# A change to a kernel

A Trainium2 kernel in raw Bass. Each change is traced through the code before it is run; then its result is given, and at the end why.

## The inputs

From the reference program:

~~~python
D_MODEL = 1024
BATCH = 1
SEQ = 512
DEPTH = 1
HEAD_DIM = 64
SSD_HEADS = 16
SSD_GROUPS = 2
SSD_STATE = 128
SSD_CONV = 4
SSD_CHUNK = 128
SSD_WIDTH = SSD_HEADS * HEAD_DIM
SSD_BC_WIDTH = SSD_GROUPS * SSD_STATE
SSD_XBC_WIDTH = SSD_WIDTH + 2 * SSD_BC_WIDTH
FOX_HEADS = 16
FOX_WIDTH = FOX_HEADS * HEAD_DIM
Q_BLOCK = 128
MIX_WIDTH = SSD_WIDTH + FOX_WIDTH
D_FF = 2816
FFN_CONV = 3
NORM_EPS = 1e-6
Z_END = SSD_WIDTH
XBC_END = Z_END + SSD_XBC_WIDTH
DT_END = XBC_END + SSD_HEADS
Q_END = DT_END + FOX_WIDTH
K_END = Q_END + FOX_WIDTH
V_END = K_END + FOX_WIDTH
IN_COLS = V_END + FOX_HEADS
PLE_DIM = 256
EPS = 1e-6
RET_HEADS = 4
RET_DK = 128
RET_DV = 128
RET_CHUNK = 128
SWA_HEADS = 8
SWA_KV_HEADS = 2
SWA_GROUP = SWA_HEADS // SWA_KV_HEADS
SWA_HD = 64
WINDOW = 128
N_GROUPS = 4
EXPERTS_PER_GROUP = 8
N_EXPERTS = N_GROUPS * EXPERTS_PER_GROUP
EXPERT_FF = 256
TOP_K = 2
RET_QK = RET_HEADS * RET_DK
RET_V = RET_HEADS * RET_DV
SWA_Q = SWA_HEADS * SWA_HD
def setup_inputs(seed=0):
    out = dict(first_inputs(seed))
    for name, value in second_inputs(seed + 1).items():
        if name != "x":
            out[name + "_2"] = value
    return out
def setup_inputs(seed=0):
    import zlib
    import numpy as np
    out = dict(_drawn_inputs(seed))
    spreads = {}
    factors = {'fox_q_norm_w': 6.348,
     'fox_k_norm_w': 5.681,
     'ffn_conv_b': 2.714,
     'mix_norm_g_2': 3.065,
     'ret_gn_g_2': 5.331,
     'ret_gn_b_2': 5.211,
     'q_norm_g_2': 8.0,
     'k_norm_g_2': 6.74,
     'attn_sinks_2': 115.165,
     'ffn_norm_g_2': 2.806,
     'b_router_group_2': 18.085,
     'b_router_expert_2': 6.475,
     'ple_gate_norm_g_2': 38.424,
     'ple_norm_g_2': 125.081}
    for name, (base, spread) in spreads.items():
        noise = np.random.default_rng([zlib.crc32(name.encode()), seed]).standard_normal(out[name].shape)
        drawn = base * np.exp(spread * noise) if base else spread * noise
        out[name] = jnp.asarray(drawn.astype(out[name].dtype))
    for name, factor in factors.items():
        out[name] = (out[name] * factor).astype(out[name].dtype)
    return out
~~~

## The kernel

This version passes the check below. Parts that the changes do not touch are left out, as marked.

~~~python
from contextlib import ExitStack
import numpy as np
import concourse.bass as bass
from concourse import mybir
F32 = mybir.dt.float32
F32R = mybir.dt.float32r
BF16 = mybir.dt.bfloat16
I32 = mybir.dt.int32
ALU = mybir.AluOpType
ACT = mybir.ActivationFunctionType
AX = mybir.AxisListType
P = 128
S = 512
T = S // P
D = 1024
DC = D // P
EPS = 1e-6
# ... lines 18 to 28 left out
TILES = NE + 2 * S // P - 1
RING = 8
# ... lines 31 to 43 left out
FIRST, UNITS = {}, {}
_at = 0
for _name, _n in PLAN:
    FIRST[_name], UNITS[_name] = _at, _n
    _at += _n
NU = _at
MOE_AT = FIRST["moe"]
XU = TILES * 8
# ... lines 52 to 61 left out
class Chain:
    def __init__(self, eng, sem):
        self.eng, self.sem, self.n = eng, sem, 0
    def mark(self, ins):
        self.n += 1
        ins.then_inc(self.sem, 1)
        return self.n
    def wait(self, n=None):
        self.eng.wait_ge(self.sem, self.n if n is None else n)
    def link(self, ins):
        self.mark(ins)
        self.wait()
def bass_two_blocks(nc, x, cst_d, rows_d, mats_d, bias_d, ident_d, identb_d, maskT_d, maskL_d, rb_d, tri_d,
                    pT_d, wstream, wexp, out):
    ctx = ExitStack()
    with ctx:
        def sem(name):
            return ctx.enter_context(nc.semaphore(name))
        base = 16512
        def at(name, shape, dt, off):
            return nc.alloc_sbuf_tensor_at(name, shape, dt, offset=base + int(off * 1024))
        ctx.enter_context(nc.sbuf_tensor("slab", [P, (229344 - 16512) // 4 - 32], F32))
        X = at("X", [P, T, D], F32, 0)
        raw = at("raw", [P, RING, 512], F32, 16)
        hi = at("hi", [P, RING, 512], F32R, 32)
        lo = at("lo", [P, RING, 512], F32R, 48)
        cst = at("cst", [P, NCST], F32, 64)
        ident = at("ident", [P, P], F32, 65.375)
# ... lines 90 to 92 left out
        small = at("small", [P, 128], F32, 66.625)
        assert NCST * 4 <= 1.375 * 1024
        A = 67.25
# ... lines 96 to 105 left out
        rows = at("rows", [P, 7, S], F32, A + 92)
# ... lines 107 to 169 left out
        gs = [at(f"gs{b}", [P, 4, S], F32, A + o) for b, o in enumerate((32, 48))]
        t1 = at("t1", [P, 4, S], F32, A + 64)
        t2 = at("t2", [P, 4, S], F32, A + 72)
        MTh = at("MTh", [P, DC, S], F32R, A)
# ... lines 174 to 180 stand in the diff
        XE = at("XE", [P, 2, D], F32, A + 24)
        LgT = at("LgT", [36, S], F32, A + 100)
        slot1 = at("slot1", [P, 2 * T, P], F32, A + 100)
# ... lines 184 to 197 left out
        YG = at("YG", [P, 8, D], F32, A)
        pTf = at("pTf", [P, 2, S], F32, A + 133.1875)
        pTh = at("pTh", [P, 2, S], F32R, A + 108)
        pTl = at("pTl", [P, 2, S], F32R, A + 112)
        ple = at("ple", [P, T, D], F32, A + 32)
        psq = at("psq", [P, 2 * T, 512], F32, A + 64)
        prow = at("prow", [P, D], F32, A + 96)
# ... lines 205 to 210 left out
        ps = ctx.enter_context(nc.psum_tensor("ps", [P, 8, 512], F32))
        def bset(s):
            return ps[:, 4 * s:4 * s + 4, :]
        x_loaded, misc_loaded = [sem(f"x_loaded{t}") for t in range(T)], sem("misc_loaded")
        raw_full = [sem(f"raw_full{i}") for i in range(RING)]
        hi_ready, lo_ready, unit_used = sem("hi_ready"), sem("lo_ready"), sem("unit_used")
        act_c, dve_c, pool_c = sem("act_c"), sem("dve_c"), sem("pool_c")
        n_ss, n_ms, n_rstd, n_xn, n_tr, n_hi, ht_lo = [sem(s) for s in "n_ss n_ms n_rstd n_xn n_tr n_hi ht_lo".split()]
        cvA, cvD, xbc_ready, z_done = [sem(s) for s in "cvA cvD xbc_ready z_done".split()]
        dtf_v, dtf_e, dtf_s, dtf_l, dtf_cs, dte_a, dte_d, tok_mm, tok_ready, ddg, dec_mm = [
            sem(s) for s in ("dtf_v dtf_e dtf_s dtf_l dtf_cs dte_a dte_d tok_mm tok_ready "
                             "ddg dec_mm").split()]
        xs_tr, xs_ready, cb_mm, cb_ready, xdw, st_mm, st_ready, dcy, sc_ready, yd_mm, yo_mm, y_done = [
            sem(s) for s in ("xs_tr xs_ready cb_mm cb_ready xdw st_mm st_ready dcy sc_ready yd_mm yo_mm "
                             "y_done").split()]
        mix_tr, mix_hi, mix_lo = [sem(s) for s in "mix_tr mix_hi mix_lo".split()]
        qkv_copied, qk_ss, qk_ln, qk_n, qk_tr = [
            sem(s) for s in "qkv_copied qk_ss qk_ln qk_n qk_tr".split()]
        fx_qk, fx_nm, fx_exp, fx_pn, fx_t, fx_pA, fx_pD, fx_pv, fx_hi, fx_lo = [
            sem(s) for s in "fx_qk fx_nm fx_exp fx_pn fx_t fx_pA fx_pD fx_pv fx_hi fx_lo".split()]
        x_res = sem("x_res")
        fc_st, fcb_full = sem("fc_st"), [sem(f"fcb_full{i}") for i in range(4)]
        cum_full = [sem(f"cum_full{i}") for i in range(5)]
        ys_ss, ys_ms, ys_rs, ys_n = [sem(s) for s in "ys_ss ys_ms ys_rs ys_n".split()]
        yo_done, dec_cp, qT_done, kT_done, etok, ff_c = [
            sem(s) for s in "yo_done dec_cp qT_done kT_done etok ff_c".split()]
        ffA, ffD, ff_sg, ff_g, ff_hi, ff_lo = [sem(s) for s in "ffA ffD ff_sg ff_g ff_hi ff_lo".split()]
        b2c, mats_loaded, rq_x, rk_tr, kz_ready, ry_mm, yr_t, yr_hi, yr_lo = [
            sem(s) for s in ("b2c mats_loaded rq_x rk_tr kz_ready ry_mm yr_t "
                             "yr_hi yr_lo").split()]
        rvar, rpow, s_tr = [
            sem(s) for s in "rvar rpow s_tr".split()]
# ... lines 243 to 250 stand in the diff
        y_add = sem("y_add")
        xe_full = [sem(f"xe_full{i}") for i in range(2)]
        ye_st = [sem(f"ye_st{i}") for i in range(2)]
        dn_full = [sem(f"dn_full{i}") for i in range(2)]
        r_d, r_e, route_loaded, e_sg, p_loaded, p_hi, p_lo, ple_done, p_sg = [
            sem(s) for s in "r_d r_e route_loaded e_sg p_loaded p_hi p_lo ple_done p_sg".split()]
        prow_loaded, out_ready, out_stored = [sem(s) for s in "prow_loaded out_ready out_stored".split()]
        block_cm = nc.Block()
        block = block_cm.__enter__()
        def col(name, i=0, n=1):
            c0 = COLS[name][0] + i
            return cst[:, c0:c0 + n]
        def col_at(name, i):
            return col(name, i) if isinstance(i, int) else cst[:, bass.ds(COLS[name][0] + i, 1)]
        def act_split(act, u, n=1):
            for i in range(u, u + n):
# ... lines 267 to 276 stand in the diff
            pe.matmul(o, al, bh, start=start, stop=False)
            pe.matmul(o, ah, bl, start=False, stop=False)
            return pe.matmul(o, ah, bh, start=False, stop=stop)
        def pe_tokens(pe, u, nk, s, Lh, Ll, k0=0, ready=None, first=True, last=True):
            for c in range(nk):
                if ready is not None:
                    pe.wait_ge(ready[0], ready[1] + c + 1)
                pe.wait_ge(lo_ready, u + c + 1)
                w = (u + c) % RING
                for t in range(T):
                    mm = mm3(pe, ps[:, 4 * s + t, :], Lh[:, k0 + c, t * P:(t + 1) * P], Ll[:, k0 + c, t * P:(t + 1) * P],
                             hi[:, w, :], lo[:, w, :], first and c == 0, last and c == nk - 1)
                mm.then_inc(unit_used, 1)
        def pe_features(pe, u, nk, s, Rh, Rl, ready=None, slot=None):
            for c in range(nk):
                if ready is not None:
                    pe.wait_ge(ready[0], ready[1] + c + 1)
                pe.wait_ge(lo_ready, u + (c + 1))
                w = ((u if slot is None else slot) + c) % RING
# ... lines 296 to 298 left out
                mm.then_inc(unit_used, 1)
        def act_norm(act, n, xnb, wname):
            for t in range(T):
                if n == 0:
                    act.wait_ge(x_loaded[t], 16)
                else:
                    act.wait_ge(x_res, XRES(n, t))
                act.activation(xnb[:, t, :], X[:, t, :], ACT.Square, accum_out=small[:, t:t + 1]).then_inc(n_ss, 1)
            if n == 0:
                act.wait_ge(misc_loaded, 80)
            for c in range(DC):
                act.wait_ge(n_tr, DC * n + c + 1)
                act.activation(HTh[:, c, :], ps[:, c, :], ACT.Identity,
                               scale=col(wname, c)).then_inc(n_hi, 1)
        def norm_mean(dve, n, t):
            dve.wait_ge(n_ss, T * n + t + 1)
            dve.tensor_scalar(small[:, 4 + t:5 + t], small[:, t:t + 1], 1.0 / D, EPS, ALU.mult, ALU.add).then_inc(n_ms, 1)
        def norm_scale(dve, n, t, xnb):
            dve.wait_ge(n_rstd, T * n + t + 1)
            dve.tensor_scalar(xnb[:, t, :], X[:, t, :], small[:, 8 + t:9 + t], None, ALU.mult).then_inc(n_xn, 1)
        def norm_rest(dve, n, wname):
            for c in range(DC):
                dve.wait_ge(n_hi, DC * n + c + 1)
                dve.scalar_tensor_tensor(HTl[:, c, :], ps[:, c, :], col(wname, c), HTh[:, c, :].bitcast(F32),
                                         ALU.mult, ALU.subtract).then_inc(ht_lo, 1)
# ... lines 324 to 330 left out
        def pool_norm(pool, n):
            for t in range(T):
                pool.wait_ge(n_ms, T * n + t + 1)
                pool.tensor_tensor(small[:, 8 + t:9 + t], small[:, 4 + t:5 + t], small[:, 12:13], ALU.pow).then_inc(n_rstd, 1)
        def pe_norm(pe, n, xnb, free):
            for s_, v_ in free:
                pe.wait_ge(s_, v_)
            for t in range(T):
                pe.wait_ge(n_xn, T * n + t + 1)
                for c in range(DC):
                    tr = pe.transpose(ps[:, c, t * P:(t + 1) * P], xnb[:, t, c * P:(c + 1) * P], ident[:, :])
                    if t == T - 1:
                        tr.then_inc(n_tr, 1)
# ... lines 344 to 353 left out
        def PE_B2(pe):
            U = FIRST
            pe_norm(pe, 2, xn2, [(x_res, 16)])
            pe.wait_ge(ht_lo, 20)
            pe_features(pe, U["rq"], 8, 0, HTh, HTl, ready=(ht_lo, 16))
            pe_features(pe, U["rk"], 8, 1, HTh, HTl)
            pe.wait_ge(b2c, 4)
            pe_tokens(pe, U["rv"], 8, 0, HTh, HTl)
            pe.wait_ge(b2c, 8)
            pe_features(pe, U["rg"], 8, 1, HTh, HTl)
            pe.wait_ge(b2c, 12)
# ... lines 365 to 368 left out
            pe.wait_ge(b2c, 16)
# ... lines 370 to 398 left out
            pe.wait_ge(b2c, 20)
            for i in range(4):
                pe.wait_ge(lo_ready, U["skv"] + i + 1)
# ... lines 402 to 408 left out
                mm.then_inc(unit_used, 1)
            pe.wait_ge(b2c, 24)
# ... lines 411 to 422 left out
            pe.wait_ge(b2c, 28)
# ... lines 424 to 444 left out
            def gates(u0, u1):
                for i in range(u0, u1):
                    if i in (8, 16):
                        pe.wait_ge(b2c, 28 + i // 2)
                    u = U["gr1"] + i
                    pe.wait_ge(lo_ready, u + 1)
# ... lines 451 to 453 left out
                    mm.then_inc(unit_used, 1)
# ... lines 455 to 471 left out
            for b in range(2):
                if b:
                    pe.wait_ge(m_r, 4)
                else:
                    pe.wait_ge(b2c, 36)
# ... lines 477 to 479 left out
                else:
                    pe.wait_ge(b2c, 40)
                pe_features(pe, U[f"so{b}"], 4, 1, ysh, ysl)
            for b in range(2):
                pe.wait_ge((m_r, m_s)[b], 8)
                pe_tokens(pe, U[f"mo{b}"], 8, b, MTh, MTl, ready=(mix_lo, 2 * DC) if b == 0 else None)
            PE_MOE(pe)
        def ACT_B2(act, w, ch):
            U = FIRST
            act_norm(act, 2, xn2, "nmix2")
            def copy(dst, src, name, func=ACT.Copy, after=()):
                def piece():
                    act.wait_ge(unit_used, FIRST[name] + UNITS[name])
# ... lines 493 to 503 left out
            for h in range(RH):
                act.wait_ge(yr_t, h + 1)
                act.activation(yrh[:, h, :], ryt[:, h, :], ACT.Copy).then_inc(yr_hi, 1)
            w.beside(U["gr0"] + 8, [copy(skv[:, j, :], ps[:, j, 0:256], "skv") for j in range(4)])
            w.upto(U["gr1"] + 7)
            for c in range(4):
                act.wait_ge(s_tr, c + 1)
                act.activation(sqT[:, c, :], ps[:, 4 + c, :], ACT.Identity, scale=small[:, 19:20]).then_inc(qT_done, 1)
            def weights(h):
# ... lines 513 to 517 left out
                act.activation(sfst[:, 3, h % 2, :], sfst[:, 1, h % 2, :], ACT.Exp, bias=col("sink", h)).then_inc(fx_exp, 1)
            def transposed(h):
# ... lines 520 to 522 left out
                act.activation(sPT[:, 0:512], ps[:, 2, :], ACT.Copy).then_inc(fx_pA, 1)
            def output(h):
                act.wait_ge(fx_pv, H1 // 2 + h + 1)
                r = slice(HD * (h % 2), HD * (h % 2) + HD)
                act.activation(ysh[r, h // 2, :], ps[r, 2, :], ACT.Copy).then_inc(fx_hi, 1)
# ... lines 528 to 545 left out
            for b in range(2):
                w.upto((U["so1"], U["mo0"])[b] + 4)
                for j in range(4):
                    act.wait_ge(m_t, 4 * b + j + 1)
                    act.activation(MTh[:, 4 * b + j, :], t1[:, j, :], ACT.Copy).then_inc(mix_hi, 1)
# ... lines 551 to 553 left out
        def DVE_B2(dve, w, ch):
# ... lines 555 to 562 left out
            def rqx_h(h):
                def piece():
                    dve.wait_ge(b2c, h + 1)
                    dve.wait_ge(mats_loaded, 16)
                    dve.tensor_tensor(per_chunk(rqx[:, h, :]), per_chunk(rqT[:, h, :]),
                                      DM[:, 1, h:h + 1, :].broadcast_to([P, T, P]), ALU.mult).then_inc(rq_x, 1)
# ... lines 569 to 571 left out
            for c in range(T - 1):
                dve.wait_ge(rk_tr, c + 1)
                dve.tensor_tensor(per_chunk(kz[:, c, :]), per_chunk(ps[:, c, :]),
                                  col("zeta", 0, RH).unsqueeze(2).broadcast_to([P, RH, P]), ALU.mult).then_inc(kz_ready, 1)
            for h in range(RH):
                dve.wait_ge(cb_mm, 2 + h + 1)
                dve.tensor_tensor(per_chunk(sT[:, h, :]), per_chunk(ps[:, 4 + h, :]),
                                  DM[:, 0, h:h + 1, :].broadcast_to([P, T, P]), ALU.mult).then_inc(cb_ready, 1)
# ... lines 580 to 598 left out
            dve.tensor_scalar(rrs[:, :].unsqueeze(2), rmv[:, :, 1:2], EPS, None, ALU.add).then_inc(rvar, 1)
# ... lines 600 to 607 left out
            for h in range(RH):
                dve.wait_ge(mix_tr, DC + h + 1)
                ch.link(dve.tensor_scalar(ryt[:, h, :], ps[:, 4 + h, :], col("gng", h), col("gnb", h), ALU.mult, ALU.add))
                dve.wait_ge(b2c, 13 + h)
                dve.tensor_tensor(ryt[:, h, :], ryt[:, h, :], rg[:, h, :], ALU.mult).then_inc(yr_t, 1)
            w.upto(U["gr0"] + 4)
            for t in range(T):
                dve.wait_ge(b2c, 17 + t)
# ... lines 616 to 618 left out
            for t in range(T):
                dve.wait_ge(b2c, 21 + t)
# ... lines 621 to 624 left out
            dve.tensor_scalar(sst[:, 1, :, :], sst[:, 0, :, :], 1.0 / HD, EPS, ALU.mult, ALU.add).then_inc(qk_ss, 1)
# ... lines 626 to 634 left out
            for h in range(RH):
                dve.wait_ge(yr_hi, h + 1)
                dve.tensor_tensor(yrl[:, h, :], ryt[:, h, :], yrh[:, h, :].bitcast(F32), ALU.subtract).then_inc(yr_lo, 1)
            w.upto(U["gr1"] + 7)
            for g in range(SKV):
                dve.wait_ge(s_tr, 5 + g)
                dve.tensor_scalar(skT[:, g, :], ps[:, 4 + g, :], col("skw"), None, ALU.mult).then_inc(kT_done, 1)
# ... lines 642 to 673 left out
            def output(h):
                r = slice(HD * (h % 2), HD * (h % 2) + HD)
                dve.wait_ge(fx_hi, H1 // 2 + h + 1)
                dve.tensor_tensor(ysl[r, h // 2, :], ps[r, 2, :], ysh[r, h // 2, :].bitcast(F32),
                                  ALU.subtract).then_inc(fx_lo, 1)
# ... lines 679 to 690 left out
            def merge(b, then1, then2):
                for j in range(4):
                    dve.wait_ge(unit_used, U[f"ro{b}"] + 4)
                    if b:
                        dve.wait_ge(mix_lo, 2 * DC + 4)
                    dve.wait_ge(b2c, 36)
                    dve.tensor_tensor(t1[:, j, :], ps[:, j, :], gr[:, 4 * b + j, :], ALU.mult).then_inc(m_r, 1)
                w.upto(then1)
                for j in range(4):
                    dve.wait_ge(unit_used, U[f"so{b}"] + 4)
                    dve.wait_ge(b2c, 40)
# ... lines 702 to 704 left out
                    dve.wait_ge(m_r, 4 * b + j + 1)
                    dve.wait_ge(m_s, 4 * b + j + 1)
                    dve.tensor_tensor(t1[:, j, :], t1[:, j, :], t2[:, j, :], ALU.add).then_inc(m_t, 1)
                for j in range(4):
                    dve.wait_ge(mix_hi, 2 * DC + 4 * b + j + 1)
                    dve.tensor_tensor(MTl[:, 4 * b + j, :], t1[:, j, :], MTh[:, 4 * b + j, :].bitcast(F32),
                                      ALU.subtract).then_inc(mix_lo, 1)
                w.upto(then2)
            def residual2(name, s_, b):
                def make(t):
                    def piece():
                        dve.wait_ge(unit_used, FIRST[name] + UNITS[name])
                        dve.tensor_tensor(X[:, t, b * 512:(b + 1) * 512], X[:, t, b * 512:(b + 1) * 512],
                                          ps[:, 4 * s_ + t, :], ALU.add).then_inc(x_res, 1)
                    return piece
                return [make(t) for t in range(T)]
            merge(0, U["ro1"] + 4, U["so1"] + 4)
# ... lines 722 to 728 stand in the diff
            pool_norm(pool, 2)
            pool.wait_ge(x_res, 16)
            pool.dma_start(DM[:, :, :, :], mats_d).then_inc(mats_loaded, 16)
            pool.dma_start(pTf[:, :, :], pT_d).then_inc(p_loaded, 16)
            pool.wait_ge(rvar, 1)
            pool.tensor_tensor(rrs[:, :], rrs[:, :], small[:, 48:49].broadcast_to([P, T * RH]), ALU.pow).then_inc(rpow, 1)
# ... lines 735 to 737 left out
            pool.tensor_tensor(sst[:, 2, :, :], sst[:, 1, :, :], small[:, 48:49].unsqueeze(2).broadcast_to([P, T, 10]),
                               ALU.pow).then_inc(rpow, 1)
            POOL_MOE(pool)
        def PE_MOE(pe):
            U = FIRST
            pe_norm(pe, 3, xn3, [(x_res, 24)])
            for u in range(2):
                pe.wait_ge(lo_ready, U["wr"] + u + 1)
                w = (U["wr"] + u) % RING
                for j in range(4):
                    c = 4 * u + j
                    pe.wait_ge(ht_lo, 24 + c + 1)
                    mm = mm3(pe, ps[:, 0, :], hi[:, w, j * P:(j + 1) * P], lo[:, w, j * P:(j + 1) * P],
                             HTh[:, c, :], HTl[:, c, :], c == 0, c == DC - 1)
                mm.then_inc(unit_used, 1)
            pe.wait_ge(lg_sb, 1)
# ... lines 754 to 776 stand in the diff
                tr.then_inc(x_tr, 1)
            pe.wait_ge(xe_full[0], 16)
            turn(0)
            pe.wait_ge(b2c, 48)
            def down(m, par, loads):
                pe.wait_ge(e_hT, m + 1)
                pe.wait_ge(dn_full[par], loads)
                if not (isinstance(m, int) and m == 0):
# ... lines 785 to 791 left out
            def body(n, par, h):
                pe.wait_ge(xt_h, n + 1)
                pe.wait_ge(xt_l, n + 1)
                if not isinstance(n, int) or n >= 2:
                    pe.wait_ge(e_h, n - 1)
                for c in range(DC):
                    pe.wait_ge(lo_ready, n * 8 + (MOE_AT + c + 1))
                    w = (MOE_AT + c) % RING
                    mm3(pe, ps[:, 2 + par, :], XTh[par][:, c, :], XTl[par][:, c, :], hi[:, w, :], lo[:, w, :],
                        c == 0, c == DC - 1).then_inc(unit_used, 1)
# ... lines 802 to 823 left out
        def PE_PLE(pe):
            U = FIRST
            pe_norm(pe, 4, xn4, [(x_res, 32), (ye_a, TILES), (ye_b, TILES)])
            pe.wait_ge(ht_lo, 36)
            pe_tokens(pe, U["pg0"], 8, 0, HTh, HTl, ready=(ht_lo, 32))
            pe_tokens(pe, U["pg1"], 8, 1, HTh, HTl)
        def ACT_MOE(act, w, ch):
# ... lines 831 to 836 stand in the diff
            act.activation(R[:, 2, :, 0:4], R[:, 1, :, 0:4], ACT.Exp).then_inc(r_e, 1)
            act.wait_ge(r_d, 3)
            act.activation(R[:, 10, :, 0:1], R[:, 9, :, 0:1], ACT.Exp).then_inc(r_e, 1)
# ... lines 840 to 849 stand in the diff
                               ).then_inc(xt_h, 1)
            xt(0, 0)
            def store(m, par, stored):
# ... lines 853 to 855 left out
                act.activation(Ye[:, par, 0:512], ps[:, 6, :], ACT.Copy).then_inc(ye_a, 1)
            def body(n, par, h):
                last = isinstance(n, int) and n == TILES - 1
                first = isinstance(n, int) and n == 0
# ... lines 860 to 862 left out
                act.wait_ge(unit_used, n * 8 + (MOE_AT + 8))
# ... lines 864 to 866 left out
                if not last:
                    for c in range(6, 8):
                        split1(act, n, c)
# ... lines 870 to 875 stand in the diff
                act.wait_ge(ye_st[i], 16 * (TILES // 2 + 1 - i))
            for t in range(T):
                act.dma_start(YG[:, :, :].rearrange("p (k t) d -> p k t d", k=2)[:, :, t, :],
                              ye_d.rearrange("(k t p) d -> p k t d", k=2, t=T)[:, :, t, :]).then_inc(x_loaded[t], 16)
            ACT_PLE(act, w)
        def split1(act, n, c):
# ... lines 882 to 895 stand in the diff
                act.wait_ge(unit_used, U[f"pg{b}"] + 8)
                for t in range(T):
                    if b:
                        act.wait_ge(out_ready, t + 1)
                    act.activation(psg[:, t, :], ps[:, 4 * b + t, :], ACT.Sigmoid).then_inc(p_sg, 1)
# ... lines 901 to 911 stand in the diff
            dve.wait_ge(r_d, 1)
            def first_of(v, n, k0, idx0=36):
                m = R[:, k0, :, 0:1]
                oh = R[:, k0 + 1, :, 0:n]
                ch.link(dve.tensor_reduce(m, v, AX.X, ALU.max))
                ch.link(dve.tensor_tensor(oh, v, m.broadcast_to([P, T, n]), ALU.is_ge))
                ch.link(dve.tensor_tensor(oh, oh, rb[:, 36:36 + n].unsqueeze(1).broadcast_to([P, T, n]), ALU.mult))
                ch.link(dve.tensor_reduce(R[:, k0 + 2, :, 0:1], oh, AX.X, ALU.max))
                ch.link(dve.tensor_tensor(oh, oh, R[:, k0 + 2, :, 0:1].broadcast_to([P, T, n]), ALU.is_equal))
                return m, oh
            gmax, g1 = first_of(L[:, :, 0:4], 4, 11)
            dve.tensor_tensor(R[:, 1, :, 0:4], L[:, :, 0:4], gmax.broadcast_to([P, T, 4]), ALU.subtract).then_inc(r_d, 1)
            pg = R[:, 3, :, 0:32].rearrange("p t (g e) -> p t g e", g=NG)
            ch.link(dve.tensor_tensor(pg, L[:, :, 4:36].rearrange("p t (g e) -> p t g e", g=NG),
                                      g1.unsqueeze(3).broadcast_to([P, T, NG, EG]), ALU.mult))
# ... lines 927 to 932 left out
            dve.tensor_tensor(R[:, 9, :, 0:1], m2, m1, ALU.subtract).then_inc(r_d, 1)
# ... lines 934 to 941 left out
            for k_, o in enumerate((o1, o2)):
                for g in range(NG):
                    ins = dve.tensor_tensor(R[:, 20 + k_, :, 8 * g:8 * g + 8], o, g1[:, :, g:g + 1].broadcast_to([P, T, 8]),
# ... lines 945 to 953 stand in the diff
            cnt, ov, inc, base, one = [ovw[:, i, :] for i in range(5)]
            ch.link(dve.tensor_copy(cnt, ps[:, 1, T * NE:(T + 1) * NE]))
            ch.mark(dve.memset(one, 1.0))
# ... lines 957 to 960 left out
            ch.link(dve.tensor_tensor(base, inc, ov, ALU.subtract))
            rk, bs, ex, qq, fl, sl = [rq_w[:, i, :, :].unsqueeze(3) for i in range(6)]
            both = [P, 2, T, NE]
            for dst, v in ((rk, rank.unsqueeze(1)), (bs, base.unsqueeze(1).unsqueeze(1)),
                           (ex, rb[:, 44:76].unsqueeze(1).unsqueeze(1))):
                ch.link(dve.tensor_tensor(R[:, 17:19, :, 0:NE], R[:, 20:22, :, 0:NE], v.broadcast_to(both), ALU.mult))
# ... lines 967 to 971 left out
            ch.link(dve.tensor_tensor(bs, bs, ex, ALU.subtract))
# ... lines 973 to 975 left out
            def per_pair(i, n):
                return rq_w[:, i, :, :].rearrange("p k t -> p (k t)").unsqueeze(2).broadcast_to([P, 2 * T, n])
            def count(n):
                return rb[:, 76:76 + n].unsqueeze(1).broadcast_to([P, 2 * T, n])
# ... lines 980 to 982 left out
            dve.tensor_tensor(rowof[:, :, :, :], tile1[:, :, :].unsqueeze(2).broadcast_to([P, 2 * T, 2, TILES]),
                              which.unsqueeze(3).broadcast_to([P, 2 * T, 2, TILES]), ALU.mult).then_inc(map_ready, 1)
            w.upto(MOE_AT + 2)
            dve.wait_ge(map_mm, 1)
            dve.tensor_scalar(sidx[:, :, :].rearrange("p a n -> p (a n)"), ps[:, 2, 0:2 * TILES], float(NOROW), None,
                              ALU.add).then_inc(sidx_ready, 1)
            w.upto(MOE_AT + 8)
            ch.link(dve.tensor_tensor(eow[:, 0:7, :], rb[:, 44:51].unsqueeze(2).broadcast_to([P, 7, NE]),
                                      inc.unsqueeze(1).broadcast_to([P, 7, NE]), ALU.is_ge))
            ch.link(dve.tensor_reduce(eow[:, 7, 0:7].unsqueeze(2), eow[:, 0:7, :], AX.X, ALU.add))
            dve.tensor_scalar(eov[:, 0:7], eow[:, 7, 0:7], NE - 1.0, None, ALU.min).then_inc(eov_ready, 1)
            def xt(k_, par):
                dve.wait_ge(xt_h, k_ + 1)
# ... lines 996 to 1004 stand in the diff
                    dve.wait_ge(ye_st[par], stored)
                dve.tensor_copy(Ye[:, par, 512:1024], ps[:, 7, :]).then_inc(ye_b, 1)
            def body(n, par, h):
                last = isinstance(n, int) and n == TILES - 1
                first = isinstance(n, int) and n == 0
# ... lines 1010 to 1020 left out
                if not first:
                    store(n - 1, 1 - par, (h - 1 + par) * 16 if not isinstance(n, int) or n >= 3 else None)
                dve.wait_ge(e_tr, n + 1)
# ... lines 1024 to 1036 stand in the diff
                    if k_:
                        dve.wait_ge(x_res, 24 + 2 * t + 1)
                    dve.scalar_tensor_tensor(X[:, t, :], YG[:, k_ * T + t, :], R[:, 6, t, 2 + k_:3 + k_], X[:, t, :],
                                             ALU.mult, ALU.add).then_inc(x_res, 1)
                if t:
                    norm_mean(dve, 4, t - 1)
                    norm_scale(dve, 4, t - 1, xn4)
            norm_mean(dve, 4, T - 1)
            norm_scale(dve, 4, T - 1, xn4)
            norm_rest(dve, 4, "nple")
# ... lines 1047 to 1053 stand in the diff
                    cc = slice(b * 512, (b + 1) * 512)
                    dve.wait_ge(p_sg, 4 * b + t + 1)
                    dve.wait_ge(ple_done, T)
# ... lines 1057 to 1075 stand in the diff
            pool.wait_ge(sidx_ready, 1)
            def gather(n):
                pool.indirect_dma_start(XE[:, n % 2, :], None, xg_d,
                                        bass.IndirectOffsetOnAxis(ap=sidx[:, 0, n:n + 1], axis=0),
                                        bounds_check=S - 1, oob_is_err=False).then_inc(xe_full[n % 2], 16)
            def scatter(n):
                pool.wait_ge(ye_a, n + 1)
                pool.wait_ge(ye_b, n + 1)
                pool.indirect_dma_start(ye_d, bass.IndirectOffsetOnAxis(ap=sidx[:, 1, n:n + 1], axis=0), Ye[:, n % 2, :],
# ... lines 1085 to 1093 stand in the diff
                if n:
                    scatter(n - 1)
            scatter(TILES - 1)
            pool_norm(pool, 4)
        @block.sync
        def _(sp):
            for t in range(T):
                sp.dma_start(X[:, t, :], x[t * P:(t + 1) * P, :]).then_inc(x_loaded[t], 16)
            for c in range(RING):
                sp.dma_start(raw[:, c, :], wstream[c]).then_inc(raw_full[c], 16)
            def reload(u0, n=RING):
                for u in range(u0, u0 + n):
                    sp.wait_ge(lo_ready, u + 1 - RING)
                    sp.dma_start(raw[:, u % RING, :], wstream[u if u < MOE_AT else u - XU]).then_inc(raw_full[u % RING], 16)
            rounds = MOE_AT // RING
            with sp.Fori(1, rounds) as i:
                for c in range(RING):
                    sp.wait_ge(lo_ready, i * RING + (c + 1 - RING))
                    sp.dma_start(raw[:, c, :], wstream[bass.ds(i * RING + c, 1)].rearrange("a p n -> (a p) n")
                                 ).then_inc(raw_full[c], 16)
            reload(rounds * RING, MOE_AT - rounds * RING)
            def gate_up(n, src):
                for c in range(8):
                    u = MOE_AT + c
                    sp.wait_ge(lo_ready, n * 8 + (u + 1 - RING))
                    sp.dma_start(raw[:, u % RING, :], src[c]).then_inc(raw_full[u % RING], 16)
# ... lines 1120 to 1126 left out
            sp.wait_ge(x_res, 24)
# ... lines 1128 to 1137 left out
            sp.wait_ge(eov_ready, 1)
# ... lines 1139 to 1151 left out
        def _(pe):
# ... lines 1153 to 1155 left out
            pe.wait_ge(ht_lo, 4)
            pe_features(pe, U["xbc0"], 8, 0, HTh, HTl, ready=(ht_lo, 0))
            pe.wait_ge(ht_lo, 8)
            for u in range(2):
                pe.wait_ge(lo_ready, U["dtf"] + u + 1)
# ... lines 1161 to 1165 left out
                mm.then_inc(unit_used, 1)
# ... lines 1167 to 1390 left out
            def upto(self, n):
                if n > self.n:
                    self.one(self.eng, self.n, n - self.n)
                    self.n = n
# ... lines 1395 to 1406 left out
        def _(act):
# ... lines 1408 to 1419 left out
            def conv_x(b, m):
                def piece():
# ... lines 1422 to 1425 left out
                    act.activation(acc[:, m, :], ps[:, 4 * (b % 2) + m, :], ACT.Identity,
                                   scale=col("cw", 4 * kk + 3), bias=col("cb", kk)).then_inc(cvA, 1)
# ... lines 1428 to 1505 left out
            for g in range(2):
# ... lines 1507 to 1511 left out
                for t in range(T):
                    ins = act.activation((xw, xd)[g][:, t, :], Y1[:, t, g * 512:(g + 1) * 512], ACT.Square,
                                         accum_out=small[:, 24 + 2 * t + g:25 + 2 * t + g])
# ... lines 1515 to 1542 left out
            def weights(p, g):
                for e in range(2):
                    act.wait_ge(fx_nm, 6 * p + 2 * g + e + 1)
                    k_ = 2 * (p % 2) + e
                    for i, _o in FG[g][1]:
                        pb = Pb[k_][:, FOFF[i]:FOFF[i] + (i + 1) * P]
                        ins = act.activation(pb, pb, ACT.Exp, bias=fst[:, 0, k_, i:i + 1], scale=-1.0,
                                             accum_out=fst[:, 1, k_, i:i + 1])
# ... lines 1551 to 1583 left out
            def split8(u0):
                for c in range(RING):
                    sl = (U["up0"] + c) % RING
# ... lines 1587 to 1631 left out
        def _(dve):
# ... lines 1633 to 1818 left out
            def squares(b, t):
                def piece():
                    src = (q, k)[b // 2][:, t, (b % 2) * 512:(b % 2 + 1) * 512]
                    dve.wait_ge(qkv_copied, 4 * b + t + 1)
                    ch.wait()
                    ch.link(dve.tensor_tensor(sqr[:, t % 2, :], src, src, ALU.mult))
                    ch.mark(dve.tensor_reduce(qst[:, b // 2, t, 8 * (b % 2):8 * (b % 2) + 8],
                                              heads(sqr[:, t % 2, :]), AX.X, ALU.add))
                return piece
# ... lines 1828 to 1915 left out
            def split8(u0):
                for c in range(RING):
                    sl = (U["up0"] + c) % RING
                    dve.wait_ge(hi_ready, u0 + (c + 1))
                    dve.tensor_tensor(lo[:, sl, :], raw[:, sl, :], hi[:, sl, :].bitcast(F32), ALU.subtract
                                      ).then_inc(lo_ready, 1)
                    yield
            def post_f(b, s_, pump):
# ... lines 1924 to 1942 left out
                for m in range(2):
                    dve.wait_ge(ff_hi, b * 2 + (m + 1))
                    if isinstance(b, int):
                        dve.tensor_tensor(gl[:, 2 * b + m, :], fg[:, m, :], gh[:, 2 * b + m, :].bitcast(F32),
                                          ALU.subtract).then_inc(ff_lo, 1)
                    else:
                        dve.tensor_tensor(gl[:, bass.ds(b * 2 + m, 1), :], fg[:, m:m + 1, :],
                                          ghF[:, bass.ds(b * 2 + m, 1), :], ALU.subtract).then_inc(ff_lo, 1)
                    pump()
            ghF = gh[:, :, :].bitcast(F32)
            dve.memset(small[:, 58:59], 0.0).then_inc(ff_lo, 1)
# ... lines 1954 to 1968 left out
        def _(pool):
            pool.memset(small[:, 12:16], -0.5).then_inc(pool_c, 1)
            pool.memset(small[:, 48:56], -0.5).then_inc(pool_c, 1)
# ... lines 1972 to 1974 left out
            pool.dma_start(fc_d, rows[64:64 + H1, 2, :]).then_inc(fc_st, 16)
            pool.dma_start(cum_d, rows[0:H1, 2, :]).then_inc(fc_st, 16)
# ... lines 1977 to 1980 left out
            def load_cum(h):
                if h >= 5:
                    pool.wait_ge(dcy, h - 4)
                pool.dma_start(cum[h % 5][:, :], cum_d[h:h + 1, :].broadcast_to([P, S])).then_inc(cum_full[h % 5], 16)
# ... lines 1985 to 2015 left out
            pool.wait_ge(ys_ms, 1)
            pool.tensor_tensor(small[:, 40:48], small[:, 32:40], small[:, 48:56], ALU.pow).then_inc(ys_rs, 1)
            pool.wait_ge(dcy, H1)
            for h in range(H1):
                if h >= 4:
                    pool.wait_ge(fx_nm, 6 * ((h - 4) // 2 + 1))
                pool.dma_start(fcb[:, h % 4, :], fc_d[h:h + 1, :].broadcast_to([P, S])).then_inc(fcb_full[h % 4], 16)
# ... lines 2023 to 2065 left out
def _units(inputs):
# ... lines 2067 to 2077 left out
    for u in range(2):
        for j in range(4):
            rows = slice((4 * u + j) * P, (4 * u + j + 1) * P)
# ... lines 2081 to 2112 left out
def _arrays(inputs):
# ... lines 2114 to 2116 left out
    diff = (i - j).astype(np.float64)
    dm = np.where((diff >= 0)[:, None, :], np.exp(np.maximum(diff, 0)[:, None, :] * LOG_GAMMA[None, :, None]), 0.0) * P ** -0.5
    xi = np.broadcast_to(np.exp((np.arange(P) + 1.0)[None, :] * LOG_GAMMA[:, None])[None], (P, RH, P))
    mats = np.stack([dm, xi], axis=1).astype(np.float32)
    rel = np.arange(P)[:, None] + P - np.arange(2 * P)[None, :]
    slopes = np.exp2(-8.0 * np.arange(1, SH + 1) / SH)
    bias = np.where(((rel >= 0) & (rel < P))[:, None, :], -slopes[None, :, None] * rel[:, None, :].astype(np.float64), NEG)
    rb = np.zeros((P, NRB), np.float32)
    rb[:, 76:76 + P] = np.arange(P)
    token = np.arange(S).reshape(T, P).T
# ... lines 2127 to 2130 left out
    rb[:, 0:4] = f("b_router_group_2")[0]
    rb[:, 4:36] = f("b_router_expert_2")[0]
    rb[:, 36:44] = 8 - np.arange(8)
    rb[:, 44:76] = np.arange(32)
# ... lines 2135 to 2141 stand in the diff
        "maskL": np.where(i > j, NEG, 0.0).astype(bf16),
        "rb": rb, "tri": tri.astype(bf16),
        "pT": np.ascontiguousarray(f("p_2")[0, 0].T).reshape(2, P, S).transpose(1, 0, 2),
        "wstream": _units(inputs), "wexp": _experts(inputs),
    }
def kernel(**inputs):
# ... lines 2148 to 2151 left out
    for name, a in _arrays(inputs).items():
        a = np.ascontiguousarray(a)
        arrays[f"in_{name}"] = a
        args.append(nc.dram_tensor(f"in_{name}", a.shape, mybir.dt.from_np(a.dtype), kind="ExternalInput").ap())
    args.append(nc.dram_tensor("out_dram", (S, D), F32, kind="ExternalOutput").ap())
    bass_two_blocks(nc, *args)
    r = _run(nc, [arrays], core_ids=[0])
    return r.results[0]["out_dram"].reshape(1, S, D)
~~~

## The check

Each version is built for the chip and then run in the instruction-level simulator with its race detector on. The run must end, and the outputs must be finite and agree with the reference within bounds. A version can fail by a data race, a semaphore race, a deadlock, NaN or inf, wrong values, a read of memory that it has not written, or a refusal by the build. The simulator fills memory that was never written with NaN and refuses most reads of bytes that still belong to an earlier tile.

## Change 1, to the kernel above

~~~diff
--- before.py
+++ after.py
@@ -174,7 +174,6 @@
         MTl = at("MTl", [P, DC, S], F32R, A + 16)
         xn3 = at("xn3", [P, T, D], F32, A + 48)
         rawd = at("rawd", [P, 2, 4, 512], F32, A + 80)
-        grow = at("grow", [P, D], F32, A + 96)
         Ye = at("Ye", [P, 2, D], F32, A)
         XTh = [at(f"XTh{i}", [P, DC, P], F32R, A + o) for i, o in ((0, 8), (1, 16))]
         XTl = [at(f"XTl{i}", [P, DC, P], F32R, A + o) for i, o in ((0, 12), (1, 20))]
@@ -243,8 +242,8 @@
         sx_l = sem("sx_l")
         m_t, m_r, m_s, sbias_loaded = [
             sem(s) for s in "m_t m_r m_s sbias_loaded".split()]
-        lg_sb, lg_tr, xg_f, xg_st, mb_ready, rk_mm, map_ready, map_mm, sidx_ready, eov_ready, x_tr, xt_h, xt_l, xe_zero = [
-            sem(s) for s in ("lg_sb lg_tr xg_f xg_st mb_ready rk_mm map_ready map_mm sidx_ready eov_ready x_tr xt_h xt_l xe_zero"
+        lg_sb, lg_tr, xg_st, mb_ready, rk_mm, map_ready, map_mm, sidx_ready, eov_ready, x_tr, xt_h, xt_l, xe_zero = [
+            sem(s) for s in ("lg_sb lg_tr xg_st mb_ready rk_mm map_ready map_mm sidx_ready eov_ready x_tr xt_h xt_l xe_zero"
                              ).split()]
         e_h, e_tr, e_hT, dn_mm, ye_a, ye_b, pool_y, xw_ready = [
             sem(s) for s in "e_h e_tr e_hT dn_mm ye_a ye_b pool_y xw_ready".split()]
@@ -267,10 +266,18 @@
                 act.wait_ge(raw_full[i % RING], 16 * (i // RING + 1))
                 if i >= RING:
                     act.wait_ge(unit_used, i - RING + 1)
-                act.activation(hi[:, i % RING, :], raw[:, i % RING, :], ACT.Copy).then_inc(hi_ready, 1)
+                if MOE_AT <= i < MOE_AT + XU:
+                    act.activation(hi[:, i % RING, :], raw[:, i % RING, :], ACT.Identity,
+                                   scale=col("nffn2", (i - MOE_AT) % 8)).then_inc(hi_ready, 1)
+                else:
+                    act.activation(hi[:, i % RING, :], raw[:, i % RING, :], ACT.Copy).then_inc(hi_ready, 1)
         def dve_split(dve, u, n=1):
             for i in range(u, u + n):
                 dve.wait_ge(hi_ready, i + 1)
+                if MOE_AT <= i < MOE_AT + XU:
+                    dve.scalar_tensor_tensor(lo[:, i % RING, :], raw[:, i % RING, :], col("nffn2", (i - MOE_AT) % 8),
+                                             hi[:, i % RING, :].bitcast(F32), ALU.mult, ALU.subtract).then_inc(lo_ready, 1)
+                    continue
                 dve.tensor_tensor(lo[:, i % RING, :], raw[:, i % RING, :], hi[:, i % RING, :].bitcast(F32),
                                   ALU.subtract).then_inc(lo_ready, 1)
         def mm3(pe, o, ah, al, bh, bl, start, stop):
@@ -722,7 +729,12 @@
             merge(1, U["mo0"] + 4, U["mo0"] + 8)
             w.upto(U["mo1"] + 8)
             w.upto(U["wr"] + 2)
-            for p in residual2("mo0", 0, 0) + residual2("mo1", 1, 1):
+            for p in residual2("mo0", 0, 0):
+                p()
+            dve.wait_ge(p_hi, 1)
+            dve.tensor_tensor(pTl[:, :, :], pTf[:, :, :], pTh[:, :, :].bitcast(F32), ALU.subtract).then_inc(p_lo, 1)
+            w.upto(U["ple1"] + 2)
+            for p in residual2("mo1", 1, 1):
                 p()
             DVE_MOE(dve, w, ch)
         def POOL_B2(pool):
@@ -754,23 +766,23 @@
             for t in range(T):
                 tr = pe.transpose(ps[:, 1, t * 36:(t + 1) * 36], LgT[:, t * P:(t + 1) * P], ident[0:36, 0:36])
             tr.then_inc(lg_tr, 1)
+            pe.wait_ge(ht_lo, 32)
+            pe.wait_ge(p_lo, 1)
+            pe_tokens(pe, U["ple0"], 2, 1, pTh, pTl)
             pe.wait_ge(mb_ready, 1)
-            pe.wait_ge(route_loaded, 48)
+            pe.wait_ge(route_loaded, 32)
             for t in range(T + 1):
                 for t_ in range(min(t, T - 1) + 1):
                     mm = pe.matmul(ps[:, 1, t * NE:(t + 1) * NE], tri[:, 0 if t_ == t else 1, :], Mb[:, t_, :],
                                    start=t_ == 0, stop=t_ == min(t, T - 1))
             mm.then_inc(rk_mm, 1)
-            pe.wait_ge(ht_lo, 32)
-            pe.wait_ge(p_lo, 1)
-            pe_tokens(pe, U["ple0"], 2, 1, pTh, pTl)
+            pe.wait_ge(b2c, 44)
+            pe_tokens(pe, U["ple1"], 2, 1, pTh, pTl)
             pe.wait_ge(map_ready, 1)
             for i in range(2 * T):
                 mm = pe.matmul(ps[:, 2, 0:2 * TILES], slot1[:, i, :], rowof[:, i, :, :].rearrange("p a n -> p (a n)"),
                                start=i == 0, stop=i == 2 * T - 1)
             mm.then_inc(map_mm, 1)
-            pe.wait_ge(b2c, 44)
-            pe_tokens(pe, U["ple1"], 2, 1, pTh, pTl)
             def turn(par):
                 for c in range(DC):
                     tr = pe.transpose(ps[:, c // 4, c % 4 * P:(c % 4 + 1) * P], XE[:, par, c * P:(c + 1) * P], ident[:, :])
@@ -831,6 +843,7 @@
             act.wait_ge(x_res, 17)
             act.wait_ge(p_loaded, 16)
             act.activation(pTh[:, :, :], pTf[:, :, :], ACT.Copy).then_inc(p_hi, 1)
+            w.upto(FIRST["ple1"] + 2)
             act_norm(act, 3, xn3, "nffn2")
             w.upto(MOE_AT + 2)
             act.wait_ge(r_d, 2)
@@ -840,10 +853,13 @@
             for b in range(2):
                 act.wait_ge(unit_used, FIRST[f"ple{b}"] + 2)
                 for t in range(T):
-                    act.activation(psq[:, b * T + t, :], ps[:, 4 + t, :], ACT.Square,
-                                   accum_out=small[:, 24 + 2 * t + b:25 + 2 * t + b])
                     act.activation(ple[:, t, b * 512:(b + 1) * 512], ps[:, 4 + t, :], ACT.Copy).then_inc(b2c, 1)
                 w.upto(MOE_AT + (6, 8)[b])
+            def squares(b):
+                act.wait_ge(b2c, 48)
+                for t in range(T):
+                    act.activation(psq[:, b * T + t, :], ple[:, t, b * 512:(b + 1) * 512], ACT.Square,
+                                   accum_out=small[:, 24 + 2 * t + b:25 + 2 * t + b]).then_inc(b2c, 1)
             def xt(k_, par):
                 act.wait_ge(x_tr, k_ + 1)
                 act.activation(XTh[par][:, :, :], ps[:, 0:2, :].rearrange("p b (c r) -> p (b c) r", c=4), ACT.Copy
@@ -870,6 +886,8 @@
                     xt(n + 1, 1 - par)
                 if not first:
                     store(n - 1, 1 - par, (h - 1 + par) * 16 if not isinstance(n, int) or n >= 3 else None)
+                if isinstance(n, int) and n < 2:
+                    squares(n)
             tiles(act, body)
             store(TILES - 1, 0, (TILES // 2) * 16)
             for i in range(2):
@@ -882,14 +900,16 @@
             sl = (MOE_AT + c) % RING
             act.wait_ge(raw_full[sl], n * 16 + 16 * ((MOE_AT + c) // RING + 2))
             act.wait_ge(unit_used, n * 8 + (MOE_AT + c + 1))
-            act.activation(hi[:, sl, :], raw[:, sl, :], ACT.Copy).then_inc(hi_ready, 1)
+            act.activation(hi[:, sl, :], raw[:, sl, :], ACT.Identity, scale=col("nffn2", c)).then_inc(hi_ready, 1)
         def split2(dve, n, c):
             sl = (MOE_AT + c) % RING
             dve.wait_ge(hi_ready, n * 8 + (MOE_AT + 8 + c + 1))
-            dve.tensor_tensor(lo[:, sl, :], raw[:, sl, :], hi[:, sl, :].bitcast(F32), ALU.subtract).then_inc(lo_ready, 1)
+            dve.scalar_tensor_tensor(lo[:, sl, :], raw[:, sl, :], col("nffn2", c), hi[:, sl, :].bitcast(F32),
+                                     ALU.mult, ALU.subtract).then_inc(lo_ready, 1)
         def ACT_PLE(act, w):
             U = FIRST
             w.n = U["pg0"]
+            w.upto(U["pg0"] + 8)
             act_norm(act, 4, xn4, "nple")
             w.upto(U["pg1"] + 8)
             for b in range(2):
@@ -901,11 +921,10 @@
         def DVE_MOE(dve, w, ch):
             U = FIRST
             dve_norm(dve, 3, xn3, "nffn2")
-            w.upto(U["wr"] + 2)
             dve.wait_ge(unit_used, U["wr"] + 2)
             dve.tensor_copy(LgT[:, :], ps[0:36, 0, :]).then_inc(lg_sb, 1)
             dve.wait_ge(lg_tr, 1)
-            dve.wait_ge(route_loaded, 48)
+            dve.wait_ge(route_loaded, 32)
             L = R[:, 0, :, :]
             dve.tensor_tensor(L, ps[:, 1, 0:4 * 36].rearrange("p (t n) -> p t n", t=T),
                               rb[:, 0:36].unsqueeze(1).broadcast_to([P, T, 36]), ALU.add).then_inc(r_d, 1)
@@ -945,9 +964,6 @@
                                             ALU.mult)
             ch.link(ins)
             dve.tensor_tensor(Mb[:, :, :], O[0], O[1], ALU.add).then_inc(mb_ready, 1)
-            w.upto(U["ple0"] + 2)
-            dve.wait_ge(p_hi, 1)
-            dve.tensor_tensor(pTl[:, :, :], pTf[:, :, :], pTh[:, :, :].bitcast(F32), ALU.subtract).then_inc(p_lo, 1)
             dve.wait_ge(rk_mm, 1)
             rank = R[:, 23, :, 0:NE]
             ch.mark(dve.tensor_copy(rank, ps[:, 1, 0:T * NE].rearrange("p (t e) -> p t e", t=T)))
@@ -996,9 +1012,6 @@
                 dve.tensor_tensor(XTl[par][:, :, :], ps[:, 0:2, :].rearrange("p b (c r) -> p (b c) r", c=4),
                                   XTh[par][:, :, :].bitcast(F32), ALU.subtract).then_inc(xt_l, 1)
             xt(0, 0)
-            dve.wait_ge(b2c, 48)
-            ch.link(dve.tensor_tensor(small[:, 32:36], small[:, 24:32:2], small[:, 25:32:2], ALU.add))
-            dve.tensor_scalar(small[:, 36:40], small[:, 32:36], 1.0 / D, EPS, ALU.mult, ALU.add).then_inc(ys_ms, 1)
             def store(m, par, stored):
                 dve.wait_ge(dn_mm, m * 2 + 2)
                 if stored is not None:
@@ -1024,13 +1037,14 @@
                 if not first:
                     dve.wait_ge(dn_mm, n * 2)
                 dve.tensor_copy(hT[:, :], ps[:, 4, 0:EF]).then_inc(e_hT, 1)
+                if isinstance(n, int) and n == 2:
+                    dve.wait_ge(b2c, 56)
+                    ch.link(dve.tensor_tensor(small[:, 32:36], small[:, 24:32:2], small[:, 25:32:2], ALU.add))
+                    dve.tensor_scalar(small[:, 36:40], small[:, 32:36], 1.0 / D, EPS, ALU.mult, ALU.add).then_inc(ys_ms, 1)
             tiles(dve, body)
             store(TILES - 1, 0, (TILES // 2) * 16)
-            dve.wait_ge(ys_rs, 1 + 1)
-            dve.wait_ge(prow_loaded, 16)
-            for t in range(T):
-                dve.scalar_tensor_tensor(ple[:, t, :], ple[:, t, :], small[:, 40 + t:41 + t], prow[:, :],
-                                         ALU.mult, ALU.mult).then_inc(ple_done, 1)
+            w.n = U["pg0"]
+            w.upto(U["pg0"] + 8)
             for t in range(T):
                 dve.wait_ge(x_loaded[t], 32)
                 for k_ in range(2):
@@ -1047,7 +1061,11 @@
             DVE_PLE(dve, w, ch)
         def DVE_PLE(dve, w, ch):
             U = FIRST
-            w.n = U["pg0"]
+            dve.wait_ge(ys_rs, 1 + 1)
+            dve.wait_ge(prow_loaded, 16)
+            for t in range(T):
+                dve.scalar_tensor_tensor(ple[:, t, :], ple[:, t, :], small[:, 40 + t:41 + t], prow[:, :],
+                                         ALU.mult, ALU.mult).then_inc(ple_done, 1)
             w.upto(U["pg1"] + 8)
             for b in range(2):
                 for t in range(T):
@@ -1057,19 +1075,15 @@
                     ch.link(dve.tensor_tensor(ple[:, t, cc], ple[:, t, cc], psg[:, t, :], ALU.mult))
                     dve.tensor_tensor(X[:, t, cc], X[:, t, cc], ple[:, t, cc], ALU.add).then_inc(out_ready, 1)
         def POOL_MOE(pool):
-            pool.wait_ge(x_res, 24)
+            pool.wait_ge(m_r, 8)
             pool.dma_start(rb[:, :], rb_d).then_inc(route_loaded, 16)
-            pool.dma_start(grow[:, :], rows_d[0]).then_inc(route_loaded, 16)
             pool.dma_start(tri[:, :, :], tri_d).then_inc(route_loaded, 16)
             pool_norm(pool, 3)
-            pool.wait_ge(route_loaded, 48)
-            pool.wait_ge(n_tr, 32)
             for t in range(T):
-                pool.tensor_tensor(xn3[:, t, :], xn3[:, t, :], grow[:, :], ALU.mult).then_inc(xg_f, 1)
-                pool.wait_ge(xg_f, t + 1)
+                pool.wait_ge(n_xn, 3 * T + t + 1)
                 pool.dma_start(xg_d[t * P:(t + 1) * P, :], xn3[:, t, :]).then_inc(xg_st, 16)
-            pool.dma_start(prow[:, :], rows_d[1]).then_inc(prow_loaded, 16)
-            pool.wait_ge(unit_used, FIRST["wr"] + 2)
+            pool.dma_start(prow[:, :], rows_d).then_inc(prow_loaded, 16)
+            pool.wait_ge(unit_used, FIRST["wr"])
             pool.memset(XE[:, :, :], 0.0).then_inc(xe_zero, 1)
             pool.wait_ge(xe_zero, 1)
             pool.wait_ge(xg_st, 16 * T)
@@ -1085,9 +1099,10 @@
                                         None, bounds_check=2 * S - 1, oob_is_err=False).then_inc(ye_st[n % 2], 16)
             gather(0)
             gather(1)
-            pool.wait_ge(ys_ms, 1 + 1)
-            pool.tensor_tensor(small[:, 40:44], small[:, 36:40], small[:, 48:52], ALU.pow).then_inc(ys_rs, 1)
             for n in range(TILES):
+                if n == 4:
+                    pool.wait_ge(ys_ms, 1 + 1)
+                    pool.tensor_tensor(small[:, 40:44], small[:, 36:40], small[:, 48:52], ALU.pow).then_inc(ys_rs, 1)
                 if n + 2 < TILES:
                     pool.wait_ge(x_tr, n + 1)
                     gather(n + 2)
@@ -2135,7 +2150,7 @@
     tri = np.stack([(j < i), np.ones((P, P), bool)], axis=1)
     return {
         "x": f("x")[0], "cst": _columns(inputs),
-        "rows": np.stack([np.broadcast_to(f("ffn_norm_g_2")[0], (P, D)), np.broadcast_to(f("ple_norm_g_2")[0], (P, D))]),
+        "rows": np.broadcast_to(f("ple_norm_g_2")[0], (P, D)),
         "mats": mats, "bias": bias.astype(np.float32), "ident": np.eye(P, dtype=np.float32),
         "identb": np.eye(P).astype(bf16),
         "maskT": np.where(j > i, 0.0, 1.0).astype(bf16),
~~~

### Trace

1. Hunks in order.
 - `grow` (A+96) and semaphore `xg_f` go.
 - `act_split`/`dve_split` scale units MOE_AT..MOE_AT+XU by `col("nffn2", ...)`, touching `hi`, `lo`.
 - DVE writes `pTl` between the two `residual2` groups and splits up to ple1+2.
 - PE runs ple0 before the rank matmuls and ple1 before the map matmuls; `route_loaded` 48 becomes 32.
 - ACT splits ple1 early; squares move into tiles 0 and 1 (`psq`, `small[24:32]`, `b2c`).
 - `split1`/`split2` take the scale; pg0 is split before norm 4.
 - DVE's mean moves to tile 2 and the `ple` scaling to `DVE_PLE`.
 - Pool: `x_res` 24 becomes `m_r` 8, `xn3` is stored unscaled, `prow` loads from 2-D `rows_d`, and the wait before `XE`'s memset drops from `FIRST["wr"] + 2` to `FIRST["wr"]`; the pow moves to n == 4.
 - `rows` becomes one [P, D] array.

2. Is the norm gain still applied exactly once? The router path keeps it in `act_norm(act, 3, xn3, "nffn2")`. Expert rows are now plain `xn3`, and chunk c of gate/up carries feature c·128+p on partition p, so `col("nffn2", c)` is the right column. Unit i uses (i − MOE_AT) % 8 and `split1` uses c, both matching `w = (MOE_AT + c) % RING`. pg0 is numbered past the tile units, so it escapes the scale. `lo` is raw·g minus the rounded `hi`. Per-partition scale operands are legal on both engines by the Trainium skill's ScalarE and VectorE pages. Closed.

3. Do early ple splits starve the ring? Let W = FIRST["wr"], with PE order wr (2), ple0 (2), ple1 (2), MoE at W+6. Unit W+5 needs `unit_used` W−2, six of mo1's eight units, which need neither `p_hi` nor the second residual. ACT reaches `p_hi` on `x_res` 17, given by the mo0 residual before DVE waits `p_hi`. MOE_AT+2 ends at W+7 and needs W; MOE_AT+6 ends at W+11 and needs W+4, after ple0; MOE_AT+8 ends at W+13 and needs W+6, after ple1. No cycle.

4. PE reorder. ple0 writes banks 4–7 after `ht_lo` 32, so norm 3's reads there are over. Rank matmuls write bank 1 after `mb_ready`, behind DVE's logit reads. ple1 waits `b2c` 44, the four copies of half 0. ACT passes `r_d` 2 and 3 before those copies, and DVE gives both before `mb_ready`, so DVE's `rk_mm` wait closes no loop. Map matmuls use bank 2. `turn(0)` waits `b2c` 48. Banks are ordered.

5. Counts. `b2c` runs 44, 48, then 52 and 56 from `squares(0)` and `squares(1)`; `squares` waits 48, so its `ple` reads follow completed copies. DVE waits 56 at tile 2, and Pool waits `ys_ms` 2 at n == 4. Pool's n = 3 work needs only tile 2's output, so no cycle shows. The helper `tiles` is left out; `n >= 2` and `n >= 3` tests on ints suggest that tiles 0 to 2 are peeled. `route_loaded` 32 is two DMAs at 16 each, the full total the Trainium skill's DMA page requires.

6. Pool's stores. `pool.wait_ge(n_xn, 3 * T + t + 1)` gives 13..16, exactly norm 3's writes of `xn3`. PE's transposes only read `xn3`, so the dropped `n_tr` 32 wait is not needed for that buffer. `prow` at A+96..100 follows these waits, and its [P, D] source matches.

7. What does the removed wr wait protect? `pool.memset(XE[:, :, :], 0.0)` writes 8 KiB, A+24..A+32. The known overlap is `MTl`, A+16..A+32, last read by mo1. Was the old wait there for mo1? The old code opened with `pool.wait_ge(x_res, 24)`, and the mo1 residual behind it waits mo1's last unit. mo1 was therefore already covered, and +2 added the router matmuls. Those read `hi`, `lo`, `HTh` and `HTl`.

8. Does `HTl` lie under `XE`? Its declaration is left out, so placement is inferred. `HTh`/`HTl` need 16 KiB each.
 - A+32..48 is excluded: `ple` lives there through norm 4.
 - A+48..64 holds `xn3`, the transpose source while HT is written.
 - `pTh` at A+108..112 is written before `act_norm` 3 and read after it, so HT is not there.
 - From A+116, 32 KiB would pass the slab's end near A+140.
 - Of the aligned choices, A+64..96 and A+0..32 remain. `rows` at A+92 is a block-one buffer, and HT must outlive it for q, k and v, which speaks against the first.
 - A+0..32 is where `MTh`/`MTl`, then `Ye`, `XTh`, `XTl`, `XE` and `YG` sit, all used when HT is dead. The gate buffers, written while HT is live, begin at A+32.
 The printed offsets point to A+0..32, with `XE` over `HTl` chunks 4–7.

9. Timing under that layout. Pool passes `n_xn` 16 as soon as DVE scales row block 3. `unit_used` W already holds by then, because `n_xn` follows the mo1 residual. The memset then has no order with PE's last transposes, with `norm_rest` writing `HTl[:, 4..7]`, or with the wr matmuls reading it. `xe_zero` is waited only by Pool. Engines run independently unless a semaphore orders them (the Trainium skill's architecture page), so this would be a write/write and write/read race, and it could zero half the router's low parts.

10. Remaining places. `rb` and `tri` now load at `m_r` 8, while so1 and mo1 may still run; their addresses are left out. `psq` (A+64..80) is now written during tiles 0 and 1; it clears `rawd` (A+80) and `ple`. `prow` is read after norm 4 by DVE; `psg` and `xn4` offsets are left out. `pTl` at A+112 is written after all gate reads by DVE, with mo1's `MTh`/`MTl` in flight, so nothing printed conflicts. Early pg0 splits need the last tile's `unit_used`, and ACT reaches them after the `ye_st` waits, whose stores DVE issues before its own pg0 split; no deadlock.

11. Weighing. Arithmetic, ring, banks and counts close. The leading fault is the weakened wait before the `XE` memset: the old value added the router's reads of HT, and the printed offsets place HT beneath `XE`. It rests on an inferred address, so it is likely rather than certain. Early `rb` loading and later `psq` writes rank below it, of the same kind. The forecast is a data race.

Verdict before the run: it fails with a data race (chance of passing: 36 in 100).

### Result

The version failed with a data race.

~~~text
RaceCondition: Single-core race (core 0)
WRITE(HTl_60) without proper synchronization with prior op WRITE(XE_153) which is Pool instruction #89, but this WRITE is only synchronized with Pool instructions through #83.
Prior Instruction I-12714 :  PL Memset wait:S[unit_used]>=362 out=[dt.float32@XE_153_set:[[2048, 128], [1, 2048]]] mode=Const constant=0  update:S[xe_zero]++1
Current Instruction I-12000 : DVE TensorScalarPtr wait:S[n_hi]>=29 out=[dt.float32r@HTl_60_set+2048:[[4096, 128], [1, 512]]] in=[dt.float32@ps_set+2048:[[4096, 128], [1, 512]], dt.float32@cst_53_set+28:[[328, 128], [1, 1]], dt.float32@HTh_59_set+2048:[[4096, 128], [1, 512]]] op0=AluOpType.mult reverse0=False op1=AluOpType.subtract reverse1=False apply_transpose=False is_tensor_scalar_addr=False is_scalar_tensor_tensor=True is_tensor_tensor_scan=False negate_second_output=False  update:S[ht_lo]++1
~~~

## Trying a fix

Step 9 found this race: Pool's memset of `XE_153`, waiting only `unit_used` 362, is unordered with DVE's `HTl_60` write at +2048, chunk 4 (`n_hi` 29). Restoring the router's two units to that wait orders both the write and PE's later reads before it.

~~~diff
--- before.py
+++ after.py
@@ -1084,5 +1084,5 @@
                 pool.dma_start(xg_d[t * P:(t + 1) * P, :], xn3[:, t, :]).then_inc(xg_st, 16)
             pool.dma_start(prow[:, :], rows_d).then_inc(prow_loaded, 16)
-            pool.wait_ge(unit_used, FIRST["wr"])
+            pool.wait_ge(unit_used, FIRST["wr"] + 2)
             pool.memset(XE[:, :, :], 0.0).then_inc(xe_zero, 1)
             pool.wait_ge(xe_zero, 1)
~~~

Router unit W+1 is counted only after PE has waited `ht_lo` 32 and read the last `HTl` chunk, so the memset follows every access. Neither router unit needs Pool's gather, so no cycle forms. The remaining risk is a second fault hidden behind this one: `psq` writes during tiles 0 and 1 over a left-out buffer, or a tile 2 that the left-out `tiles` does not peel. Chance of passing: 77 in 100.

The patched version passed the check.

The run confirms that this wait was the fault and that no second one showed in the simulator; the patched version was not run on a chip. The patch cures the race: the memset follows norm 3's `HTl` writes and the router's reads. It gives up one line of the change, the lowered wait, and with it the memset's overlap with the router. The forecast's two doubts rested on left-out lines and did not come true.

## Why change 1 failed

The deciding rule is the checker's own: two accesses to shared bytes by different engines, at least one of them a write, need a semaphore path. Before the change, the wait for the router's two units was that path. By the page that step 9 cites the hazard is real, so a chip could lose router low parts or leave `XE` nonzero (not run).

The trace in hindsight. The forecast was right, and by the true cause: steps 7 to 9 decided it. Step 8 inferred the address, whose declaration is left out; the message settles the overlap.

Step 5 is false where it says "Pool's n = 3 work needs only tile 2's output": at n = 3 Pool also runs `pool.wait_ge(x_tr, n + 1)`, which is 4, tile 3's transposes. Its no-cycle finding is unaffected.

Step 4 is false where it says that `turn(0)` waits `b2c` 48: that wait is printed after the call `turn(0)`; the wait before the call is for `xe_full[0]` 16. Its bank finding stands, because `turn` writes banks 0 and 1 and DVE's reads there come before `sidx_ready`, which Pool's first gather waits.

Step 10 is false where it says that DVE issues the stores behind `ye_st`: Pool's `scatter` issues them, after `ye_a` and `ye_b`. DVE's `store` gives the last `ye_b` before its pg0 split, so the no-deadlock finding stands.

Step 10's lesser doubts, the early `rb` load and the `psq` writes, are unchanged in the patched version; its pass settles them for the simulator only. Steps 5 and 10 also leaned on left-out code.

To carry over. When a wait before a write into an overlaid buffer is lowered, list the reads and writes of the earlier tenant that the old count covered, and check that another wait still orders each of them.
